# A change to a kernel

A Trainium2 kernel in Tile. Each change is traced through the code before it is run; then its result is given, and at the end why.

## The inputs

From the reference program:

~~~python
D_MODEL = 1024
BATCH = 1
SEQ = 512
DEPTH = 1
HEAD_DIM = 64
NSA_HEADS = D_MODEL // 2 // HEAD_DIM
NSA_KV_GROUPS = 2
CMP_BLOCK = 32
CMP_STRIDE = 16
CMP_HIDDEN = 256
SEL_BLOCK = 64
SEL_TOPN = 16
NSA_WINDOW = 512
SWA_HEADS = D_MODEL // 2 // HEAD_DIM
SWA_KV_HEADS = 2
SWA_WINDOW = 128
REL_BUCKETS = 32
REL_MAX_DIST = 128
MEM_LEN = 256
XATTN_HEADS = 4
XATTN_HEAD_DIM = D_MODEL // XATTN_HEADS
D_FF = ((8 * D_MODEL // 3 + 127) // 128) * 128
NSA_WIDTH = NSA_HEADS * HEAD_DIM
NSA_KV_WIDTH = NSA_KV_GROUPS * HEAD_DIM
SWA_WIDTH = SWA_HEADS * HEAD_DIM
SWA_KV_WIDTH = SWA_KV_HEADS * HEAD_DIM
IN_WIDTH = NSA_WIDTH + 6 * NSA_KV_WIDTH + 3 * NSA_HEADS + SWA_WIDTH + 2 * SWA_KV_WIDTH + 2 * D_MODEL
Q_BLOCK = 128
EPS = 1e-6
NEG_INF = -1e30
FORCE = 1e4
kernel_name = 'hybrid_nsa_swa_sink_macaron_layer'
~~~

The reference program's inputs, by name, type and shape:

~~~text
x: float32 [1, 512, 1024]
mem: float32 [1, 256, 1024]
norm_ffn1: float32 [1, 1024]
w1_gate: float32 [1, 1024, 2816]
w1_up: float32 [1, 1024, 2816]
w1_down: float32 [1, 2816, 1024]
norm_mix: float32 [1, 1024]
w_in: float32 [1, 1024, 4120]
cmp_pe_k: float32 [1, 32, 64]
cmp_w1_k: float32 [1, 2048, 256]
cmp_w2_k: float32 [1, 256, 64]
cmp_pe_v: float32 [1, 32, 64]
cmp_w1_v: float32 [1, 2048, 256]
cmp_w2_v: float32 [1, 256, 64]
attn_sinks: float32 [1, 8]
rel_bias: float32 [32, 16]
w_up_a: float32 [1, 512, 1024]
w_up_b: float32 [1, 512, 1024]
w_out: float32 [1, 1024, 1024]
norm_xattn: float32 [1, 1024]
norm_mem: float32 [1, 1024]
w_xq: float32 [1, 1024, 1024]
w_xkv: float32 [1, 1024, 2048]
w_xo: float32 [1, 1024, 1024]
norm_ffn2: float32 [1, 1024]
w2_gate: float32 [1, 1024, 2816]
w2_up: float32 [1, 1024, 2816]
w2_down: float32 [1, 2816, 1024]
norm_final: float32 [1024]
~~~

## The kernel

This version passes the check below. Parts that the changes do not touch are left out, as marked.

~~~python
import math
from contextlib import ExitStack
import numpy as np
import concourse.bass as bass
import concourse.tile as tile
from concourse import mybir
from concourse._compat import with_exitstack
F32 = mybir.dt.float32
F32R = mybir.dt.float32r
AF = mybir.ActivationFunctionType
ALU = mybir.AluOpType
AX = mybir.AxisListType
PSUM = bass.MemoryType.PSUM
P = 128
D = 1024
S = 512
KT = D // P
NT = S // P
FF = 2816
FT = FF // P
MEM = 256
MT = MEM // P
NCMP = 31
EPS = 1e-6
NEG = -1e30
BIG = 3.0e38
SA = 912
FA = 1040
FB = 384
VC = 408
DOWN = (8, 8, 6)
OFF = (0, 128, 384, 768)
NB = 30
AHEAD = 40
LB = 3
PB = 3
STEP = 512
SCALE_V = (128, 512)
QA = 4
QB0 = 14
QB = 2
UP0 = 2
UPD = 2
WA = 27
SLOT_A = "STSffTSfPSTSfPTffPfP"
SLOT_B = "fSSfTTSfffPP"
GRP = ((0,), (1,), (2, 3))
@with_exitstack
def hybrid_layer(ctx: ExitStack, tc: tile.TileContext, a: dict):
    nc = tc.nc
    V, A, T = nc.vector, nc.scalar, nc.tensor
    g = ctx.enter_context(tc.tile_pool(name="g", bufs=1))
    ps = ctx.enter_context(tc.tile_pool(name="ps", bufs=1, space=PSUM))
    def bank(tag):
        n = {"d": 3, "s": 2, "t": 2, "o": 1}[tag]
        return ps.tile([P, 512], F32, tag=tag, name=f"ps_{tag}", bufs=n)
    def f32(ap):
        return ap.bitcast(F32)
    def big(dt, name):
        return g.tile([P, S], dt, tag="B", name=name, bufs=NB)
    def raw_tile():
        return g.tile([P, 1024], F32, tag="wr", name="wr", bufs=3)
    def split(h, l, src):
        A.activation(h, src, AF.Copy)
        V.tensor_sub(l, src, f32(h))
    def wpair():
        return (g.tile([P, 1024], F32R, tag="wh", name="wh", bufs=2),
                g.tile([P, 1024], F32R, tag="wl", name="wl", bufs=2))
    def wload(src, cols=1024):
        raw = raw_tile()
        nc.sync.dma_start(raw[:, :cols], src)
        h, l = wpair()
        with tc.high_priority(offset=AHEAD):
            for c in range(0, cols, STEP):
                e = min(cols, c + STEP)
                split(h[:, c:e], l[:, c:e], raw[:, c:e])
        return h, l
    def dense_steps(out, chunks, mh, ml, first=None):
        total = 3 * sum(n for _, n in chunks)
        i = k = 0
        for src, n in chunks:
            h, l = first or wload(src, n * P)
            for kk in range(n):
                c = slice(kk * P, (kk + 1) * P)
                for w, m in ((h, mh[k]), (h, ml[k]), (l, mh[k])):
                    yield T.matmul(out, w[:, c], m, start=i == 0, stop=i == total - 1)
                    i += 1
                k += 1
    def dense(*args):
        for _ in dense_steps(*args):
            pass
    x = [big(F32, f"x{k}") for k in range(KT)]
    def load_x(k):
        nc.sync.dma_start(x[k], a["x"][k * P:(k + 1) * P, :])
    raw0 = [raw_tile(), raw_tile()]
    src0 = [a["w1_gate"][0], a["w1_up"][0]]
    gains = g.tile([P, 6 * KT], F32, name="gains")
    nc.scalar.dma_start(gains, a["gains"])
    def load_w(i, c0, c1):
        nc.sync.dma_start(raw0[i][:, c0:c1], src0[i][:, c0:c1])
    load_w(0, 0, 256)
    load_x(0)
    load_w(1, 0, 256)
    load_x(1)
    load_w(0, 256, 1024)
    load_x(2)
    load_w(1, 256, 1024)
    for k in range(3, KT):
        load_x(k)
    ident = g.tile([P, P], F32, name="ident")
    nc.gpsimd.dma_start(ident, a["ident"])
    ones = g.tile([P, 1], F32, name="ones")
    V.memset(ones, 1.0)
    xh = [g.tile([P, S], F32R, name=f"xh{k}") for k in range(KT)]
    xl = [g.tile([P, S], F32R, name=f"xl{k}") for k in range(KT)]
    class Norm:
        def __init__(self, width, tag, nsq=1, tsq=None, tacc=None):
            self.tsq = tsq or ("sq" + tag, nsq)
            self.tacc = tacc or ("acc" + tag, 1)
            self.w = width
            self.n = width // P
            self.tag = tag
            self.acc = None
        def feed(self, pool, src):
            sq = pool.tile([P, self.w], F32, tag=self.tsq[0], name="sq", bufs=self.tsq[1])
            A.activation(sq[:, :self.w], src, AF.Square)
            if self.acc is None:
                self.acc = pool.tile([P, self.w], F32, tag=self.tacc[0], name="acc", bufs=self.tacc[1])
                V.tensor_copy(self.acc[:, :self.w], sq[:, :self.w])
            else:
                V.tensor_add(self.acc[:, :self.w], self.acc[:, :self.w], sq[:, :self.w])
        def sums(self):
            st = bank("t")
            for j in range(self.n):
                T.matmul(st[:, j:j + 1], self.acc[:, j * P:(j + 1) * P], ones, start=True, stop=True)
            return st
        def sums2(self, more, c0):
            st = bank("t")
            n = more.shape[1] // P
            for i, (src, o) in enumerate(((self.acc, c0), (more, 0))):
                for j in range(n):
                    T.matmul(st[:, j:j + 1], src[:, o + j * P:o + (j + 1) * P], ones,
                             start=i + j == 0, stop=i == 1, skip_group_check=True)
            return st
        def rstd(self, st, n):
            v = g.tile([P, NT], F32, tag="nv", name="nv", bufs=2)[:, :n]
            r = g.tile([P, NT], F32, tag="nr" + self.tag, name="nr", bufs=2)[:, :n]
            e = g.tile([P, NT], F32, tag="ne", name="ne", bufs=2)[:, :n]
            V.tensor_scalar(v, st[:, :n], 1.0 / D, EPS, op0=ALU.mult, op1=ALU.add)
            A.activation(e, v, AF.Sqrt)
            V.reciprocal(r, e)
            V.tensor_mul(e, r, v)
            V.scalar_tensor_tensor(e, e, -0.5, r, op0=ALU.mult, op1=ALU.mult)
            V.scalar_tensor_tensor(r, e, 1.5, r, op0=ALU.add, op1=ALU.mult)
            return r
        def finish(self):
            n = self.n
            r = self.rstd(self.sums(), n)
            bc = bank("t")
            for j in range(n):
                T.matmul(bc[:, j * P:(j + 1) * P], r[:, j:j + 1].to_broadcast([P, P]), ident,
                         start=True, stop=True)
            rb = g.tile([P, S], F32, tag="rb" + self.tag, name="rb", bufs=1)[:, :self.w]
            A.activation(rb, bc[:, :self.w], AF.Copy)
            self.r, self.rb = r, rb
            return self
    def gain(i, k):
        return gains[:, i * KT + k:i * KT + k + 1]
    def scale_split(h, l, src, gcol):
        A.activation(h, src, AF.Copy, scale=gcol)
        V.scalar_tensor_tensor(l, src, gcol, f32(h), op0=ALU.mult, op1=ALU.subtract)
    def ffn(pool, tag, rb, nrm, gi, first=None, hook=None, done=None):
        def act(n):
            return pool.tile([P, S], F32R, tag="act", name=n, bufs=2 * FT - (NB - KT))
        ah, al = [], []
        for f in range(FT):
            mk = act if 2 * f >= NB - KT else (lambda n: big(F32R, n))
            ah.append(mk("ah"))
            al.append(mk("al"))
            pg, pu = bank("d"), bank("d")
            fg, fu = first if first and f == 0 else (None, None)
            dense(pg, [(a[f"w{tag}_gate"][f], KT)], xh, xl, fg)
            t1 = pool.tile([P, S], F32, tag="t1", name="t1", bufs=2)
            V.tensor_mul(t1, pg, rb())
            s1 = pool.tile([P, S], F32, tag="s1", name="s1", bufs=2)
            A.activation(s1, t1, AF.Silu)
            V.tensor_mul(s1, s1, rb())
            dense(pu, [(a[f"w{tag}_up"][f], KT)], xh, xl, fu)
            ac = pool.tile([P, S], F32, tag="ac", name="ac", bufs=2)
            V.tensor_mul(ac, pu, s1)
            split(ah[f], al[f], ac)
            if hook:
                hook(f)
        for m in range(KT):
            pd = bank("d")
            src = a[f"w{tag}_down"][m]
            ch, o = [], 0
            for n in DOWN:
                ch.append((src[:, o * P:(o + n) * P], n))
                o += n
            if done and m == KT - 1:
                for c0 in (0, S // 2):
                    c = slice(c0, c0 + S // 2)
                    dense(pd[:, :S // 2], ch, [t[:, c] for t in ah], [t[:, c] for t in al])
                    V.scalar_tensor_tensor(x[m][:, c], pd[:, :S // 2], 0.5, x[m][:, c], op0=ALU.mult, op1=ALU.add)
                    done(m, c0)
                    pd = bank("d") if c0 == 0 else None
                continue
            dense(pd, ch, ah, al)
            V.scalar_tensor_tensor(x[m], pd, 0.5, x[m], op0=ALU.mult, op1=ALU.add)
            if done:
                done(m)
                continue
            scale_split(xh[m], xl[m], x[m], gain(gi, m))
            nrm.feed(pool, x[m])
    fa_d = tc.dram_tile([8, FA], F32, name="fa_d")
    fb_d = tc.dram_tile([8, FB], F32, name="fb_d")
    fa_r = tc.dram_tile([8, P, FA], F32, name="fa_r")
    fb_r = tc.dram_tile([8, P, FB], F32, name="fb_r")
    x_d = tc.dram_tile([KT, P, S], F32, name="x_d")
    with tc.tile_pool(name="f1", bufs=1, reuse_waits="tile") as pool:
        first = [wpair(), wpair()]
        def part(i, c0, c1):
            h, l = first[i]
            split(h[:, c0:c1], l[:, c0:c1], raw0[i][:, c0:c1])
        part(0, 0, 256)
        for k in range(KT):
            scale_split(xh[k], xl[k], x[k], gain(0, k))
            if k < 3:
                part(*((1, 0, 256), (0, 256, 1024), (1, 256, 1024))[k])
        n1 = Norm(S, "x", 3)
        for k in range(KT):
            n1.feed(pool, x[k])
        n1.finish()
        tb = {}
        def tables(f):
            if f == 0:
                tb["rel"] = pool.tile([33, 16], F32, name="rel")
                tb["oh32"] = pool.tile([P, FA + FB], F32, name="oh32")
                nc.gpsimd.dma_start(tb["rel"], a["rel"])
                nc.gpsimd.dma_start(tb["oh32"], a["oh"])
            if f != 5:
                return
            rel, oh32 = tb["rel"], tb["oh32"]
            rr = pool.tile([P, 16], F32R, name="rr")
            oh = pool.tile([P, FA + FB], F32R, name="oh")
            V.memset(rr.bitcast(F32), 0.0)
            A.activation(rr[:33], rel, AF.Copy)
            V.tensor_sub(rr[64:97], rel, f32(rr[:33]))
            A.activation(oh, oh32, AF.Copy)
            fa = pool.tile([8, FA], F32, name="fa")
            fb = pool.tile([8, FB], F32, name="fb")
            for dst, c0, w, hs in ((fa, 0, FA, slice(0, 8)), (fb, FA, FB, slice(8, 16))):
                for c in range(0, w, 512):
                    n = min(512, w - c)
                    b = bank("t")
                    T.matmul(b[:8, :n], rr[:, hs], oh[:, c0 + c:c0 + c + n], start=True, stop=True)
                    V.tensor_copy(dst[:, c:c + n], b[:8, :n])
            nc.gpsimd.dma_start(fa_d, fa)
            nc.gpsimd.dma_start(fb_d, fb)
            nc.gpsimd.dma_start(fa_r, fa_d.unsqueeze(1).to_broadcast([8, P, FA]))
            nc.gpsimd.dma_start(fb_r, fb_d.unsqueeze(1).to_broadcast([8, P, FB]))
        n2 = Norm(S, "x", 3)
        ffn(pool, "1", lambda: n1.rb, n2, 1, first, tables)
        for k in range(KT):
            nc.gpsimd.dma_start(x_d[k], x[k])
        n2.finish()
    rb, rs = n2.rb, n2.r
    n3 = Norm(S, "x", tsq=("q32", 1), tacc=("osw", 1))
    with tc.tile_pool(name="mix", bufs=1, reuse_waits="tile") as mp:
        def tmp(tag, n=1, dt=F32):
            return mp.tile([P, S], dt, tag=tag, name=tag, bufs=n)
        def small(name, w=4, n=3):
            return mp.tile([P, w], F32, tag="sm" + name, name=name, bufs=n)
        def ltile():
            return mp.tile([P, 1280], F32, tag="L", name="L", bufs=LB)
        def win(i):
            return [(a["w_in"][i], KT)]
        sinks = mp.tile([P, 8], F32, name="sinks")
        nc.gpsimd.dma_start(sinks, a["sinks"].to_broadcast([P, 8]))
        nsink = mp.tile([P, 8], F32, name="nsink")
        V.tensor_scalar(nsink, sinks, -1.0, None, op0=ALU.mult)
        rowm = mp.tile([P, 1], F32, name="rowm")
        nc.gpsimd.dma_start(rowm, a["rowm"])
        hr = mp.tile([P, NT], F32, name="hr")
        V.tensor_scalar(hr, rs, 0.5, None, op0=ALU.mult)
        cst = ltile()
        pe, w2k, w2v, zero = cst[:, :64], cst[:, 64:320], cst[:, 320:448], cst[:, 448:576]
        nc.gpsimd.dma_start(pe, a["pe"])
        nc.gpsimd.dma_start(w2k, a["w2k"])
        nc.gpsimd.dma_start(w2v, a["w2v"])
        V.memset(zero, 0.0)
        vcs = [[mp.tile([P, P], F32R, name=f"vcs{gg}{i}") for i in range(2)] for gg in range(2)]
        fh = [big(F32R, "fh").rearrange("p (j c) -> p j c", c=P) for _ in range(4)]
        fl = [big(F32R, "fl").rearrange("p (j c) -> p j c", c=P) for _ in range(4)]
        def compress_in(kind):
            pj = bank("d")
            dense(pj, win(kind), xh, xl)
            c32 = tmp("q32")
            V.tensor_mul(c32, pj, rb)
            cv = c32.rearrange("p (n s) -> p n s", s=16)
            for b in range(2):
                f = big(F32, "F")
                nc.gpsimd.memset(f, 0.0)
                f = f.rearrange("p (j g n) -> p j g n", g=2, n=32)
                for par in range(2):
                    for gg in range(2):
                        src = cv[gg * 64:(gg + 1) * 64, b:b + NCMP, par::2].rearrange("p n j -> p j n")
                        pv = pe[gg * 64:(gg + 1) * 64, kind * 32 + (par != gg) * 16 + b * 8:][:, :8]
                        V.tensor_add(f[par * 64:(par + 1) * 64, :, gg, :NCMP], src,
                                     pv.unsqueeze(2).to_broadcast([64, 8, NCMP]))
                f = f.rearrange("p j g n -> p j (g n)")
                for c in range(2):
                    o = slice(kind * 64, kind * 64 + 64)
                    split(fh[2 * b + c][:, :, o], fl[2 * b + c][:, :, o], f[:, 4 * c:4 * c + 4, :])
        def compress_mlp(between):
            ph = bank("s")
            for c in range(8):
                h, l = wload(a["cw1"][c])
                for jl in range(2):
                    jp = 2 * c + jl
                    mh, ml = fh[jp // 4][:, jp % 4, :], fl[jp // 4][:, jp % 4, :]
                    wc = slice(jl * 512, jl * 512 + 512)
                    for z, (w, m) in enumerate(((h, mh), (h, ml), (l, mh))):
                        T.matmul(ph, m, w[:, wc], start=jp == 0 and z == 0, stop=jp == 15 and z == 2)
                if c in between:
                    between[c]()
# ... lines 328 to 331 left out
            V.tensor_mul(u, hx, hx)
            V.tensor_scalar(u, u, 0.044715, 1.0, op0=ALU.mult, op1=ALU.add)
            V.tensor_mul(u, u, hx)
            A.activation(u, u, AF.Tanh, scale=math.sqrt(2.0 / math.pi))
            V.scalar_tensor_tensor(hx, u, 1.0, hx, op0=ALU.add, op1=ALU.mult)
            V.tensor_scalar(hx, hx, 0.5, None, op0=ALU.mult)
            b = bank("t")
# ... lines 339 to 360 left out
        def wide(n):
            return mp.tile([P, 544], F32R, tag="kks", name=n, bufs=4)
        def keys(i, mk=None, c0=0):
            pj = bank("d")
            dense(pj, win(i), xh, xl)
# ... lines 366 to 396 left out
        gsig = mp.tile([P, 24, NT], F32, name="gsig")
        vst = [mp.tile([P, 6, 2, 64], F32R, name=f"vst{i}") for i in range(NT)]
# ... lines 399 to 404 left out
        V.tensor_scalar(gsig, gsig, 0.5, 0.5, op0=ALU.mult, op1=ALU.add)
# ... lines 406 to 420 left out
        def spread(pt, n):
            h = tmp("pth", PB, F32R)
            l = tmp("ptl", PB, F32R)
            A.activation(h[:, :n], pt[:, :n], AF.Copy)
            V.tensor_sub(l[:, :n], pt[:, :n], f32(h[:, :n]))
            return h, l
        def gather(po, o32, gg):
            own = slice(gg * 64, gg * 64 + 64)
            oth = slice(64 - gg * 64, 128 - gg * 64)
            t = tmp("osw")
            A.activation(t[own], po[oth], AF.Copy)
            V.tensor_add(o32[own], po[own], t[own])
        def pvmm(po, cols, w, h, l, src, start=False):
            T.matmul(po[:, cols], w, h[:, src], start=start, stop=False, skip_group_check=True)
            T.matmul(po[:, cols], w, l[:, src], start=False, stop=False, skip_group_check=True)
        def score(out, q, i, kk, ks):
            tk = slice(i * P, (i + 1) * P)
            first = T.matmul(out, q[:, tk], kk[0][:, ks], start=True, stop=False)
            T.matmul(out, q[:, tk], kk[1][:, ks], start=False, stop=True)
            return first
        def scale_rows(sl, r):
            if sl.shape[1] in SCALE_V:
                V.tensor_scalar(sl, sl, r, None, op0=ALU.mult)
            else:
                A.activation(sl, sl, AF.Copy, scale=r)
        def head_a(h, q):
            gg = h // 4
            hd = {}
            def start(br):
                if br:
                    hd["strip"] = mp.tile([P, SA], F32, tag="strA", name="strA", bufs=2)
                    fap = fa_r[h, 0, 127:127 + SA]
                    nc.gpsimd.dma_start(hd["strip"], bass.AP(fap.tensor, fap.offset, [[FA - 1, P], [1, SA]]))
                else:
                    hd["lc"] = mp.tile([P, NT, 32], F32, tag="lc", name="lc", bufs=2)
                hd[br] = ltile(), small("ms"), small("ss")
            def cadd(i, src):
                c = 31 + (3 - i) * P
                V.tensor_add(hd["lc"][:, i, :], src, hd["strip"][:, c:c + 497:16])
# ... lines 460 to 479 left out
            def norm(br):
                L, ms, ss = hd[br]
                r = small("r")
                V.reciprocal(r, ss)
                V.tensor_mul(r, r, gsig[:, (br + 1) * 8 + h, :])
                for i in (0, 1, 2, 3):
                    scale_rows(L[:, OFF[i]:OFF[i] + (i + 1) * P], r[:, i:i + 1])
            def cmp_norm():
# ... lines 488 to 499 left out
                c2 = hd["c2"] = mp.tile([P, 256], F32R, tag="c2", name="c2", bufs=1)
                cz = c2.rearrange("p (a z i) -> p a z i", a=2, z=2)
                split(cz[:, :, 0, :], cz[:, :, 1, :], lc.rearrange("p (a i) n -> p a (i n)", a=2))
            def turn(br, g):
                if br and g == 0:
                    hd["po"] = bank("o")
                pt = bank("t")
                if g == 3:
                    for pr in range(2):
                        T.transpose(pt[:, pr * P:(pr + 1) * P], f32(hd["c2"][:, pr * P:(pr + 1) * P]), ident)
                    ph = tmp("pth", PB, F32R)
                    A.activation(ph[:, :256], pt[:, :256], AF.Copy)
                    hd["pt", br, g] = ph, None
                    return
                L = hd[br][0]
                c = 0
                for s in GRP[g]:
                    for i in range(s, NT):
                        T.transpose(pt[:, c:c + P], L[:, OFF[i] + s * P:OFF[i] + (s + 1) * P], ident)
                        c += P
                hd["pt", br, g] = spread(pt, c)
# ... lines 521 to 535 left out
            def unit(br):
                ss = [lambda: (start(br), rows(br, 3))] + [lambda i=i: rows(br, i) for i in (2, 1, 0)]
                ss.append(lambda: (norm(br), None if br else cmp_norm()))
                n = 3 if br else 4
                return (ss, [lambda g=g: turn(br, g) for g in range(n)],
                        [lambda g=g: values(br, g) for g in range(n)],
                        None if br else lambda o32: gather(hd["po"], o32, gg))
            return [unit(1), unit(0)]
        def head_b(h, q):
            gg = h // 4
            hd = {}
            def part(i):
                return hd["L"][:, i * 256 + (P if i == 0 else 0):(i + 1) * 256]
            def start():
                hd["strip"] = mp.tile([P, 256], F32, tag="strB", name="strB", bufs=2)
                fap = fb_r[h, 0, 127:127 + 256]
                nc.gpsimd.dma_start(hd["strip"], bass.AP(fap.tensor, fap.offset, [[FB - 1, P], [1, 256]]))
                hd["L"], hd["ms"], hd["ss"] = ltile(), small("ms"), small("ss")
            def rows(pr):
                sp = bank("s")
                two = []
                for i in (2 * pr, 2 * pr + 1):
                    c = (i % 2) * 256
                    lo = P if i == 0 else 0
                    o = sp[:, c + lo:c + 256]
                    score(o, q, i, kkb[gg], slice(max(i - 1, 0) * P, (i + 1) * P))
                    two.append((i, lo, o))
                for i, lo, o in two:
                    V.tensor_tensor_reduce(part(i), o, hd["strip"][:, lo:], -1.0, BIG, ALU.add, ALU.min,
                                           hd["ms"][:, i:i + 1])
# ... lines 566 to 579 left out
            def turn(g):
                if g == 0:
                    hd["po"] = bank("o")
                pt = bank("t")
                c = 0
                for s in grps[g]:
                    for i in range(s, min(s + 2, NT)):
                        o = i * 256 + (P if i == s else 0)
                        T.transpose(pt[:, c:c + P], hd["L"][:, o:o + P], ident)
                        c += P
                hd["pt", g] = spread(pt, c)
            def values(g):
                ph, pl = hd["pt", g]
                c = 0
                for s in grps[g]:
                    n = min(256, S - s * P)
                    pvmm(hd["po"], slice(s * P, s * P + n), vst[s][:, 4 + gg].rearrange("p z d -> p (z d)"),
                         ph, pl, slice(c, c + n), start=s == 0)
                    c += n
# ... lines 599 to 602 left out
        def gate(ab, m):
            pj = bank("d")
            yield from dense_steps(pj, win((13, 21)[ab] + m), xh, xl)
            t = big(F32, "gate")
            V.tensor_mul(t, pj, rb)
            A.activation(t, t, AF.Tanh, scale=0.5)
            gt[ab, m] = t
        def up(which, m0, oh, ol, then):
            h, l = wload(a[which][m0 // 2])
            for mm in range(2):
                pj = bank("d")
                n = 0
                for k in range(4):
                    c = slice((mm * 4 + k) * P, (mm * 4 + k + 1) * P)
                    for w, m in ((h, oh[k]), (h, ol[k]), (l, oh[k])):
                        yield T.matmul(pj, w[:, c], m, start=n == 0, stop=n == 11)
                        n += 1
                then(m0 + mm, pj)
        def up_a(m, pj):
            V.scalar_tensor_tensor(gt[0, m], gt[0, m], 1.0, pj, op0=ALU.add, op1=ALU.mult)
        oah, oal, obh, obl = [], [], [], []
        def run(steps):
            for _ in steps:
                pass
# ... lines 627 to 633 left out
        def pull(n):
            end = made["n"] + n
            while made["n"] < end and rest:
                mm = next(rest[0], None)
                if mm is None:
                    rest.pop(0)
                    continue
                made["n"] += 1
                made["last"] = mm
# ... lines 643 to 649 left out
        def unit(u):
            j, z, h, k = units[u]
            if (j, z) not in heads:
                while 5 + j not in qs:
                    pull(1)
                heads[j, z] = (head_a if j < 4 else head_b)(h, qs[5 + j][z])
            return heads[j, z][k]
# ... lines 657 to 693 left out
        def up_b(m, pj):
            t = tmp("zg", 2)
            V.scalar_tensor_tensor(t, gt[1, m], 1.0, pj, op0=ALU.add, op1=ALU.mult)
            V.tensor_add(t, t, gt[0, m])
            mh[m], ml[m] = big(F32R, "mh"), big(F32R, "ml")
            split(mh[m], ml[m], t)
# ... lines 700 to 727 left out
    with tc.tile_pool(name="xa", bufs=1, reuse_waits="tile") as xp:
        def halves(n):
            out = []
            for k in range(0, KT, 2):
                t = big(F32R, n)
                out += [t[:, :MEM], t[:, MEM:]]
            return out
        def tmp(tag, n=1, dt=F32):
            return xp.tile([P, S], dt, tag=tag, name=tag, bufs=n)
# ... lines 737 to 745 left out
        for f in range(2):
            pj = [bank("d") for _ in range(MT)]
            for c in range(4):
                h, l = wload(a["w_xv"][f, c])
                for kk in range(2):
                    k = 2 * c + kk
                    w = slice(kk * 512, kk * 512 + 512)
                    for t in range(MT):
                        tk = slice(t * P, (t + 1) * P)
                        for z, (m, ww) in enumerate(((gh, h), (gh, l), (gl, h))):
                            T.matmul(pj[t], m[k][:, tk], ww[:, w], start=k == 0 and z == 0,
                                     stop=k == KT - 1 and z == 2)
            for t in range(MT):
                v32 = tmp("tmp", 3)
                V.tensor_scalar(v32, pj[t], nm.r[:, t:t + 1], None, op0=ALU.mult)
                split(vh[t][f], vl[t][f], v32)
        oh = [(big(F32R, "oh") if k < 4 else tmp("o", 8, F32R)) for k in range(KT)]
        ol = [(big(F32R, "ol") if k < 4 else tmp("o", 8, F32R)) for k in range(KT)]
        def xq(hd):
            out = []
            for dt in range(2):
                pj = bank("d")
                dense(pj, [(a["w_xq"][2 * hd + dt], KT)], xh, xl)
                q32 = tmp("tmp", 3)
                V.scalar_tensor_tensor(q32, pj, 1.0 / 16, n3.rb, op0=ALU.mult, op1=ALU.mult)
                h = tmp("xqh", 4, F32R)
                l = tmp("xql", 4, F32R)
                split(h, l, q32)
                out.append((h, l))
            return out
        def xscores(hd, q):
            L = xp.tile([P, NT, MEM], F32, tag="xL", name="xL", bufs=2)
            ss = xp.tile([P, NT], F32, tag="xs", name="xs", bufs=2)
            mx = xp.tile([P, NT], F32, tag="xm", name="xm", bufs=2)
            for i in range(NT):
                sp = bank("s")[:, :MEM]
                tk = slice(i * P, (i + 1) * P)
                n = 0
                for dt in range(2):
                    k = 2 * hd + dt
                    for m, w in ((q[dt][0], kh[k]), (q[dt][0], kl[k]), (q[dt][1], kh[k])):
                        T.matmul(sp, m[:, tk], w, start=n == 0, stop=n == 5)
                        n += 1
                V.tensor_reduce(mx[:, i:i + 1], sp, axis=AX.X, op=ALU.max, negate=True)
                A.activation(L[:, i, :], sp, AF.Exp, bias=mx[:, i:i + 1], accum_out=ss[:, i:i + 1])
            r = xp.tile([P, NT], F32, tag="xr", name="xr", bufs=2)
            V.reciprocal(r, ss)
            for i in range(NT):
                V.tensor_scalar(L[:, i, :], L[:, i, :], r[:, i:i + 1], None, op0=ALU.mult)
            return L
        def xvalues(hd, L):
            pts = []
            for t in range(MT):
# ... lines 799 to 802 left out
                l = tmp("xpl", 4, F32R)
                split(h, l, pt)
                pts.append((h, l))
            for dt in range(2):
                po = bank("o")
                n = 0
                c = slice((hd % 2) * 256 + dt * P, (hd % 2) * 256 + (dt + 1) * P)
                for t in range(MT):
                    for w, m in ((vh, pts[t][0]), (vh, pts[t][1]), (vl, pts[t][0])):
                        T.matmul(po, w[t][hd // 2][:, c], m, start=n == 0, stop=n == 5)
                        n += 1
                split(oh[2 * hd + dt], ol[2 * hd + dt], po)
        qn = xq(0)
        for hd in range(4):
            q = qn
            if hd < 3:
                qn = xq(hd + 1)
            xvalues(hd, xscores(hd, q))
        n4 = Norm(S, "x")
        for m in range(KT):
            pj = bank("d")
            dense(pj, [(a["w_xo"][m], KT)], oh, ol)
            V.tensor_add(x[m], pj, x[m])
            scale_split(xh[m], xl[m], x[m], gain(3, m))
            n4.feed(xp, x[m])
        n4.finish()
    n5 = Norm(S, "x", 3)
    with tc.tile_pool(name="f2", bufs=1, reuse_waits="tile") as pool:
        gx = []
        halves = [[], []]
        def turn(half, i, ks):
            if len(halves[half]) <= i:
                halves[half].append(bank(("ssot", "ddds")[half][i]))
            for k in ks:
                c = (k - 4 * half) * P
                T.transpose(halves[half][i][:, c:c + P], gx[k][:, i * P:(i + 1) * P], ident)
        def finish(c0):
            c = slice(c0, c0 + S // 2)
            tiles = range(c0 // P, c0 // P + 2)
            m = KT - 1
            sq = pool.tile([P, S // 2], F32, tag="sqx", name="sq", bufs=3)
            A.activation(sq, x[m][:, c], AF.Square)
            V.tensor_scalar(gx[m][:, c], x[m][:, c], gain(4, m), None, op0=ALU.mult)
            for i in tiles:
                turn(1, i, range(4, m))
            st = n5.sums2(sq, c0)
            for i in tiles:
                turn(1, i, (m,))
            r = n5.rstd(st, 2)
            for i in tiles:
                o = pool.tile([P, D], F32, tag="out", name="out", bufs=2)
                rr = r[:, i % 2:i % 2 + 1]
                A.activation(o[:, :512], halves[0][i], AF.Copy, scale=rr)
                V.tensor_scalar(o[:, 512:], halves[1][i], rr, None, op0=ALU.mult)
                if c0:
                    nc.scalar.dma_start(a["out"][i * P:(i + 1) * P, :512], o[:, :512])
                    nc.sync.dma_start(a["out"][i * P:(i + 1) * P, 512:], o[:, 512:])
                else:
                    (nc.sync if i % 2 else nc.scalar).dma_start(a["out"][i * P:(i + 1) * P, :], o)
        def done(m, c0=0):
            if c0 == 0:
                gx.append(pool.tile([P, S], F32, tag=("t1", "t1", "s1", "s1", "ac", "ac", "t1", "t1")[m],
                                    name="gx", bufs=2))
            if m == KT - 1:
                finish(c0)
                return
            A.activation(gx[m], x[m], AF.Copy, scale=gain(4, m))
            n5.feed(pool, x[m])
            if m == 3:
                for i in range(NT):
                    turn(0, i, range(4))
        ffn(pool, "2", lambda: n4.rb, n5, None, done=done)
OUT = (S, D)
def _tiles(w):
    kk, n = w.shape
    return np.ascontiguousarray(
        w.reshape(kk // P, P, n // P, P).transpose(2, 1, 0, 3).reshape(n // P, P, kk))
def _buckets():
    d = np.arange(S)
    dm = np.maximum(d, 1).astype(np.float32)
    large = 16 + (np.log(dm / np.float32(16)) / np.float32(math.log(128 / 16)) * np.float32(16)).astype(np.int32)
    large = np.minimum(large, 31)
    return np.where(d < 16, d, large)
def _onehot(width, top, limit):
    bk = _buckets()
    oh = np.zeros((33, width), np.float32)
    for c in range(width):
        d = top - c
        oh[bk[d] if 0 <= d < limit else 32, c] = 1.0
    return oh
def _layout(inp):
    f = {k: np.asarray(v) for k, v in inp.items()}
    out = {}
    out["x"] = f["x"][0].T
# ... lines 897 to 899 left out
    for t in "12":
        out[f"w{t}_gate"] = _tiles(f[f"w{t}_gate"][0])
        out[f"w{t}_up"] = _tiles(f[f"w{t}_up"][0])
        out[f"w{t}_down"] = _tiles(f[f"w{t}_down"][0])
    w = f["w_in"][0]
    def pair(c0):
        return np.concatenate(
            [w[:, c0 + hd * 64:c0 + hd * 64 + 64] for j in range(4) for hd in (j, 4 + j)], axis=1)
    cols = [w[:, 512:640], w[:, 640:768], w[:, 768:896], w[:, 1024:1152], w[:, 1816:1944],
            pair(0), pair(1304), w[:, 2072:3096], w[:, 3096:4120]]
# ... lines 910 to 913 left out
    for n in "kv":
        p = f[f"cmp_pe_{n}"][0].reshape(16, 2, 64)
        pes.append(p.transpose(1, 2, 0).reshape(P, 16))
        pes.append(p[:, ::-1].transpose(1, 2, 0).reshape(P, 16))
    out["pe"] = np.concatenate(pes, axis=1)
    w1 = np.concatenate([f[f"cmp_w1_{n}"][0].reshape(8, 2, P, 256) for n in "kv"], axis=3)
# ... lines 920 to 923 left out
    out["sinks"] = f["attn_sinks"].reshape(1, 8)
    out["rel"] = np.concatenate([f["rel_bias"], np.full((1, 16), NEG, np.float32)], axis=0)
    for n, s in (("wua", "w_up_a"), ("wub", "w_up_b")):
        r = f[s][0].reshape(2, 4, 64, D).transpose(1, 0, 2, 3).reshape(S, D)
# ... lines 928 to 935 left out
    out["ident"] = np.eye(P, dtype=np.float32)
    oh = np.concatenate([_onehot(FA, 511, S), _onehot(FB, 255, 128)], axis=1)
    gap = np.zeros((31, FA + FB), np.float32)
    out["oh"] = np.concatenate([oh, gap, oh, gap], axis=0)
    out["rowm"] = (np.arange(P) >= 31).astype(np.float32).reshape(P, 1)
    return {k: np.ascontiguousarray(v) for k, v in out.items()}
def kernel(**inputs):
    import concourse.bacc as _bacc
    import concourse.tile as _tile
    from concourse.bass_utils import run_bass_kernel_spmd as _run
    nc = _bacc.Bacc("TRN2", target_bir_lowering=False, num_devices=1)
    arrays, aps = {}, {}
    for name, v in _layout(inputs).items():
        arrays[f"in_{name}_dram"] = v
        aps[name] = nc.dram_tensor(f"in_{name}_dram", v.shape, F32, kind="ExternalInput").ap()
    aps["out"] = nc.dram_tensor("out_0_dram", OUT, F32, kind="ExternalOutput").ap()
# ... lines 952 to 956 left out
~~~

## The check

Each version is built for the chip and then run in the instruction-level simulator with its race detector on. The run must end, and the outputs must be finite and agree with the reference within bounds. A version can fail by a data race, a semaphore race, a deadlock, NaN or inf, wrong values, a read of memory that it has not written, or a refusal by the build. The simulator fills memory that was never written with NaN and refuses most reads of bytes that still belong to an earlier tile. Tile gives a tile its slot at its first write; tiles of one tag take their slots in the order in which the code first writes them, while other ready work may be reordered; a deadlock over slots is found when the kernel is built. The race detector takes semaphore waits and drains, with what follows from them, as order. Queue order serves between TensorE's matmuls and transposes, except in the row-tile case below; on another engine it does not order a compute instruction's write after an earlier compute instruction's read, whatever the distance. It also counts as data races, when nothing orders them, two engines on one PSUM bank and 32-partition quadrant, reads included; two matmuls from different row tiles of one tiling mode into one bank and quadrant; and two Pool instructions in which different Q7 cores both read or both write the same 16 partitions, the cores being counted from each operand's start partition. A wait on an engine's compute instruction covers its earlier compute instructions. Most reads of SBUF or PSUM bytes last written under another tensor's name are refused, padding included.

## Change 1, to the kernel above

~~~diff
--- before.py
+++ after.py
@@ -30,7 +30,10 @@
 VC = 408
 DOWN = (8, 8, 6)
 OFF = (0, 128, 384, 768)
-NB = 30
+NB = 46
+NE = 23
+NSTD = 4
+NEARLY = 4
 AHEAD = 40
 LB = 3
 PB = 3
@@ -44,6 +47,7 @@
 WA = 27
 SLOT_A = "STSffTSfPSTSfPTffPfP"
 SLOT_B = "fSSfTTSfffPP"
+TB = ((0, 512), (512, 512), (1024, 400))
 GRP = ((0,), (1,), (2, 3))
 @with_exitstack
 def hybrid_layer(ctx: ExitStack, tc: tile.TileContext, a: dict):
@@ -111,8 +115,8 @@
     nc.gpsimd.dma_start(ident, a["ident"])
     ones = g.tile([P, 1], F32, name="ones")
     V.memset(ones, 1.0)
-    xh = [g.tile([P, S], F32R, name=f"xh{k}") for k in range(KT)]
-    xl = [g.tile([P, S], F32R, name=f"xl{k}") for k in range(KT)]
+    xh = [big(F32R, f"xh{k}") for k in range(KT)]
+    xl = [big(F32R, f"xl{k}") for k in range(KT)]
     class Norm:
         def __init__(self, width, tag, nsq=1, tsq=None, tacc=None):
             self.tsq = tsq or ("sq" + tag, nsq)
@@ -169,50 +173,232 @@
     def scale_split(h, l, src, gcol):
         A.activation(h, src, AF.Copy, scale=gcol)
         V.scalar_tensor_tensor(l, src, gcol, f32(h), op0=ALU.mult, op1=ALU.subtract)
-    def ffn(pool, tag, rb, nrm, gi, first=None, hook=None, done=None):
-        def act(n):
-            return pool.tile([P, S], F32R, tag="act", name=n, bufs=2 * FT - (NB - KT))
-        ah, al = [], []
-        for f in range(FT):
-            mk = act if 2 * f >= NB - KT else (lambda n: big(F32R, n))
-            ah.append(mk("ah"))
-            al.append(mk("al"))
+    def ffn(pool, tag, nrm_in, gin, nrm, gi, first=None, hook=None, done=None):
+        def ext(name, dt=F32):
+            return pool.tile([P, S], dt, tag="E", name=name, bufs=NE)
+        wsrc = {"g": a[f"w{tag}_gate"], "u": a[f"w{tag}_up"]}
+        act, ah, al = [None] * FT, [None] * FT, [None] * FT
+        def act_split(f):
+            ah[f], al[f] = (big(F32R, n) if f < 15 else ext(n, F32R) for n in ("ah", "al"))
+            split(ah[f], al[f], act[f])
+        blk = {n: [None, None] for n in ("b11", "b21", "b22", "n1", "t3", "n2", "t4")}
+        def halves(t):
+            return t.rearrange("p (j c) -> p j c", j=2)
+        def prepare(i):
+            ys = []
+            for k0 in (2 * i, 2 * i + 4):
+                y = pool.tile([P, 1024], F32, tag="S", name="y", bufs=3)
+                for j in range(2):
+                    V.scalar_tensor_tensor(y[:, j * S:(j + 1) * S], x[k0 + j], gain(gin, k0 + j), nrm_in.rb,
+                                           op0=ALU.mult, op1=ALU.mult)
+                ys.append(halves(y))
+            yt, yb = ys
+            ta, tb_, ba, bb = yt[:, :, :256], yt[:, :, 256:], yb[:, :, :256], yb[:, :, 256:]
+            sums = {n: big(F32, n + "s") for n in ("n1", "t3", "n2", "t4")}
+            v = {n: halves(t) for n, t in sums.items()}
+            V.tensor_sub(v["n1"], ta, tb_)
+            V.tensor_sub(v["t3"], bb, tb_)
+            V.scalar_tensor_tensor(v["n2"], v["n1"], -1.0, bb, op0=ALU.mult, op1=ALU.subtract)
+            V.scalar_tensor_tensor(v["t4"], v["n2"], -1.0, ba, op0=ALU.mult, op1=ALU.subtract)
+            for n, src in (("b11", ta), ("b21", ba), ("b22", bb)):
+                h, l = big(F32R, n), big(F32R, n)
+                A.activation(halves(h), src, AF.Copy)
+                V.tensor_sub(halves(l), src, halves(f32(h)))
+                blk[n][i] = h, l
+            for n in ("t3", "t4", "n2", "n1"):
+                h, l = ext(n, F32R), ext(n, F32R)
+                split(h, l, sums[n])
+                blk[n][i] = h, l
+        for f in range(NSTD):
             pg, pu = bank("d"), bank("d")
             fg, fu = first if first and f == 0 else (None, None)
-            dense(pg, [(a[f"w{tag}_gate"][f], KT)], xh, xl, fg)
-            t1 = pool.tile([P, S], F32, tag="t1", name="t1", bufs=2)
-            V.tensor_mul(t1, pg, rb())
-            s1 = pool.tile([P, S], F32, tag="s1", name="s1", bufs=2)
+            dense(pg, [(wsrc["g"][f], KT)], xh, xl, fg)
+            t1 = ext("t1")
+            V.tensor_mul(t1, pg, nrm_in.rb)
+            s1 = ext("s1")
             A.activation(s1, t1, AF.Silu)
-            V.tensor_mul(s1, s1, rb())
-            dense(pu, [(a[f"w{tag}_up"][f], KT)], xh, xl, fu)
-            ac = pool.tile([P, S], F32, tag="ac", name="ac", bufs=2)
-            V.tensor_mul(ac, pu, s1)
-            split(ah[f], al[f], ac)
+            V.tensor_mul(s1, s1, nrm_in.rb)
+            dense(pu, [(wsrc["u"][f], KT)], xh, xl, fu)
+            act[f] = big(F32, "act")
+            V.tensor_mul(act[f], pu, s1)
             if hook:
                 hook(f)
-        for m in range(KT):
-            pd = bank("d")
-            src = a[f"w{tag}_down"][m]
+            if f in (0, 1):
+                prepare(f)
+        pairs = [(w, f) for f in range(NSTD, FT, 2) for w in "gu"]
+        NQ = len(pairs)
+        q_ = [dict() for _ in range(NQ)]
+        def load(q):
+            w, f = pairs[q]
+            d = q_[q]
+            w = wsrc[w]
+            d["r1"] = raw_tile()
+            nc.sync.dma_start(d["r1"], w[f])
+            d["s"] = pool.tile([P, 1024], F32, tag="S", name="s31", bufs=3)
+            s31 = halves(d["s"])
+            o = w[f + 1]
+            nc.sync.dma_start(s31, bass.AP(o.tensor, o.offset, [[1024, P], [0, 2], [1, 512]]))
+            o = w[f]
+            nc.gpsimd.dma_start(s31, bass.AP(o.tensor, o.offset, [[1024, P], [P * 1024 + 512, 2], [1, 512]]),
+                                accum_op=ALU.add)
+        def load2(q):
+            w, f = pairs[q]
+            q_[q]["r2"] = pool.tile([P, 1024], F32, tag="R2", name="r2", bufs=1)
+            nc.sync.dma_start(q_[q]["r2"][:, 512:], wsrc[w][f + 1][:, 512:])
+        def hl(tag_, n):
+            return tuple(pool.tile([P, n], F32R, tag=tag_ + z, name=tag_ + z, bufs=1) for z in "hl")
+        def s2(q):
+            d = q_[q]
+            d["s2"] = ext("s2")
+            V.tensor_add(d["s2"], d["s"][:, 512:], d["r1"][:, :512])
+        def s4(q):
+            d = q_[q]
+            V.tensor_add(d["r2"][:, :512], d["s2"], d["r1"][:, 512:])
+        def h1(q):
+            d = q_[q]
+            d["h1"] = wpair()
+            split(*d["h1"], d["r1"])
+        def h2(q):
+            d = q_[q]
+            h, l = d["h2"] = hl("h2", 1024)
+            split(h[:, :512], l[:, :512], d["s"][:, :512])
+            split(h[:, 512:], l[:, 512:], d["s2"])
+        def h3(q):
+            d = q_[q]
+            d["h3"] = hl("h3", 512)
+            split(*d["h3"], d["s"][:, 512:])
+        def h4(q):
+            d = q_[q]
+            d["h4"] = hl("h4", 1024)
+            split(*d["h4"], d["r2"])
+        def product(out, w, c0, n, start=False):
+            i = 0
+            for k in range(4):
+                c = slice(c0 + k * P, c0 + (k + 1) * P)
+                bh, bl = (t[:, k % 2 * 256:k % 2 * 256 + 256] for t in blk[n][k // 2])
+                for ww, m in ((w[0], bh), (w[0], bl), (w[1], bh)):
+                    T.matmul(out, ww[:, c], m, start=start and i == 0, stop=i == 11, skip_group_check=True)
+                    i += 1
+        def join_b(q):
+            d = q_[q]
+            d["c2"] = ext("c2")
+            V.tensor_add(d["c2"][:, 256:], d["g"][:, 256:], d["p7"])
+        def join_a(q):
+            d = q_[q]
+            V.tensor_add(d["c2"][:, :256], d["x"], d["p7"])
+            w, f = pairs[q]
+            if w == "g":
+                d["sg1"] = ext("sg")
+                A.activation(d["sg1"], d["c2"], AF.Silu, scale=-1.0)
+            else:
+                act[f + 1] = big(F32, "act")
+                V.scalar_tensor_tensor(act[f + 1], d["c2"], -1.0, q_[q - 1]["sg1"],
+                                       op0=ALU.mult, op1=ALU.mult)
+        def out_g(q):
+            d = q_[q]
+            w, f = pairs[q]
+            if w == "g":
+                d["sg0"] = ext("sg")
+                A.activation(d["sg0"], d["g"], AF.Silu)
+            else:
+                act[f] = big(F32, "act")
+                V.tensor_mul(act[f], d["g"], q_[q - 1]["sg0"])
+        load(0)
+        load(1)
+        load2(0)
+        for _ in range(2):
+            t = bank("s")
+            T.matmul(t, xh[0][:, :P], xl[0], start=True, stop=True, skip_group_check=True)
+        s2(0)
+        h1(0)
+        h2(0)
+        early = list(range(NEARLY))
+        for q in range(NQ + 1):
+            d = q_[q] if q < NQ else None
+            e = q_[q - 1] if q else None
+            if d:
+                x_, g_ = bank("d")[:, :256], bank("s")
+                d["x"], d["g"] = x_, g_
+                product(x_, d["h1"], 0, "b11", True)
+                A.activation(g_[:, :256], x_, AF.Copy)
+                h3(q)
+                if q + 2 < NQ:
+                    load(q + 2)
+                if q + 1 < NQ:
+                    s2(q + 1)
+                p7 = bank("o")[:, :256]
+                product(p7, d["h2"], 0, "t3", True)
+                t = ext("p7")[:, :256]
+                A.activation(t, p7, AF.Copy)
+                d["p7"] = t
+                if q + 1 < NQ:
+                    h1(q + 1)
+            if e:
+                join_b(q - 1)
+                product(e["x"], e["h4"], 512, "t4")
+                join_a(q - 1)
+            if d:
+                s4(q)
+                product(x_, d["h2"], 512, "n2")
+                A.activation(g_[:, 256:], x_, AF.Copy)
+                if q + 1 < NQ:
+                    h2(q + 1)
+                product(g_[:, :256], d["h1"], 512, "b21")
+            if e:
+                product(e["g"][:, 256:], e["h4"], 0, "b22")
+                out_g(q - 1)
+            if d:
+                h4(q)
+                if q + 1 < NQ:
+                    load2(q + 1)
+                if early:
+                    act_split(early.pop(0))
+                product(g_[:, 256:], d["h3"], 0, "n1")
+        def chunks(m):
             ch, o = [], 0
             for n in DOWN:
-                ch.append((src[:, o * P:(o + n) * P], n))
+                ch.append((a[f"w{tag}_down"][m][:, o * P:(o + n) * P], n))
                 o += n
+            return ch
+        def finish_m(m, pd):
+            V.scalar_tensor_tensor(x[m], pd, 0.5, x[m], op0=ALU.mult, op1=ALU.add)
+            if done:
+                done(m)
+            else:
+                nrm.feed(pool, x[m])
+        two = [bank("d"), bank("d")]
+        o = 0
+        for c, n in enumerate(DOWN):
+            ws = [wload(*(lambda z: (z[0], z[1] * P))(chunks(m)[c])) for m in range(2)]
+            for f in range(o, o + n):
+                if ah[f] is None:
+                    act_split(f)
+            for m in range(2):
+                h, l = ws[m]
+                for kk in range(n):
+                    cc = slice(kk * P, (kk + 1) * P)
+                    f = o + kk
+                    for z, (w, v) in enumerate(((h, ah[f]), (h, al[f]), (l, ah[f]))):
+                        T.matmul(two[m], w[:, cc], v, start=f == 0 and z == 0, stop=f == FT - 1 and z == 2)
+            o += n
+        for m in range(2):
+            finish_m(m, two[m])
+        for m in range(2, KT):
+            pd = bank("d")
             if done and m == KT - 1:
                 for c0 in (0, S // 2):
                     c = slice(c0, c0 + S // 2)
-                    dense(pd[:, :S // 2], ch, [t[:, c] for t in ah], [t[:, c] for t in al])
+                    dense(pd[:, :S // 2], chunks(m), [t[:, c] for t in ah], [t[:, c] for t in al])
                     V.scalar_tensor_tensor(x[m][:, c], pd[:, :S // 2], 0.5, x[m][:, c], op0=ALU.mult, op1=ALU.add)
                     done(m, c0)
                     pd = bank("d") if c0 == 0 else None
                 continue
-            dense(pd, ch, ah, al)
-            V.scalar_tensor_tensor(x[m], pd, 0.5, x[m], op0=ALU.mult, op1=ALU.add)
-            if done:
-                done(m)
-                continue
-            scale_split(xh[m], xl[m], x[m], gain(gi, m))
-            nrm.feed(pool, x[m])
+            dense(pd, chunks(m), ah, al)
+            finish_m(m, pd)
+        if not done:
+            for m in range(KT):
+                xh[m], xl[m] = big(F32R, f"xh{m}"), big(F32R, f"xl{m}")
+                scale_split(xh[m], xl[m], x[m], gain(gi, m))
     fa_d = tc.dram_tile([8, FA], F32, name="fa_d")
     fb_d = tc.dram_tile([8, FB], F32, name="fb_d")
     fa_r = tc.dram_tile([8, P, FA], F32, name="fa_r")
@@ -228,7 +414,7 @@
             scale_split(xh[k], xl[k], x[k], gain(0, k))
             if k < 3:
                 part(*((1, 0, 256), (0, 256, 1024), (1, 256, 1024))[k])
-        n1 = Norm(S, "x", 3)
+        n1 = Norm(S, "x", tsq=("E", NE), tacc=("E", NE))
         for k in range(KT):
             n1.feed(pool, x[k])
         n1.finish()
@@ -236,32 +422,33 @@
         def tables(f):
             if f == 0:
                 tb["rel"] = pool.tile([33, 16], F32, name="rel")
-                tb["oh32"] = pool.tile([P, FA + FB], F32, name="oh32")
                 nc.gpsimd.dma_start(tb["rel"], a["rel"])
-                nc.gpsimd.dma_start(tb["oh32"], a["oh"])
-            if f != 5:
+                for i, (c0, n) in enumerate(TB):
+                    tb[i] = big(F32, "oh32")
+                    nc.gpsimd.dma_start(tb[i][:, :n], a["oh"][:, c0:c0 + n])
+            if f != 1:
                 return
-            rel, oh32 = tb["rel"], tb["oh32"]
+            rel = tb["rel"]
             rr = pool.tile([P, 16], F32R, name="rr")
-            oh = pool.tile([P, FA + FB], F32R, name="oh")
             V.memset(rr.bitcast(F32), 0.0)
             A.activation(rr[:33], rel, AF.Copy)
             V.tensor_sub(rr[64:97], rel, f32(rr[:33]))
-            A.activation(oh, oh32, AF.Copy)
-            fa = pool.tile([8, FA], F32, name="fa")
-            fb = pool.tile([8, FB], F32, name="fb")
-            for dst, c0, w, hs in ((fa, 0, FA, slice(0, 8)), (fb, FA, FB, slice(8, 16))):
-                for c in range(0, w, 512):
-                    n = min(512, w - c)
+            for i, (c0, n) in enumerate(TB):
+                oh = big(F32R, "oh")
+                A.activation(oh[:, :n], tb[i][:, :n], AF.Copy)
+                for lo, hi, hs, dst, base in ((0, FA, slice(0, 8), fa_d, 0), (FA, FA + FB, slice(8, 16), fb_d, FA)):
+                    e0, e1 = max(c0, lo), min(c0 + n, hi)
+                    if e0 >= e1:
+                        continue
                     b = bank("t")
-                    T.matmul(b[:8, :n], rr[:, hs], oh[:, c0 + c:c0 + c + n], start=True, stop=True)
-                    V.tensor_copy(dst[:, c:c + n], b[:8, :n])
-            nc.gpsimd.dma_start(fa_d, fa)
-            nc.gpsimd.dma_start(fb_d, fb)
+                    T.matmul(b[:8, :e1 - e0], rr[:, hs], oh[:, e0 - c0:e1 - c0], start=True, stop=True)
+                    t = big(F32, "fab")
+                    V.tensor_copy(t[:8, :e1 - e0], b[:8, :e1 - e0])
+                    nc.gpsimd.dma_start(dst[:, e0 - base:e1 - base], t[:8, :e1 - e0])
             nc.gpsimd.dma_start(fa_r, fa_d.unsqueeze(1).to_broadcast([8, P, FA]))
             nc.gpsimd.dma_start(fb_r, fb_d.unsqueeze(1).to_broadcast([8, P, FB]))
-        n2 = Norm(S, "x", 3)
-        ffn(pool, "1", lambda: n1.rb, n2, 1, first, tables)
+        n2 = Norm(S, "x", tsq=("E", NE), tacc=("E", NE))
+        ffn(pool, "1", n1, 0, n2, 1, first, tables)
         for k in range(KT):
             nc.gpsimd.dma_start(x_d[k], x[k])
         n2.finish()
@@ -826,7 +1013,7 @@
             scale_split(xh[m], xl[m], x[m], gain(3, m))
             n4.feed(xp, x[m])
         n4.finish()
-    n5 = Norm(S, "x", 3)
+    n5 = Norm(S, "x", tsq=("E", NE), tacc=("E", NE))
     with tc.tile_pool(name="f2", bufs=1, reuse_waits="tile") as pool:
         gx = []
         halves = [[], []]
@@ -840,7 +1027,7 @@
             c = slice(c0, c0 + S // 2)
             tiles = range(c0 // P, c0 // P + 2)
             m = KT - 1
-            sq = pool.tile([P, S // 2], F32, tag="sqx", name="sq", bufs=3)
+            sq = pool.tile([P, S], F32, tag="E", name="sq", bufs=NE)[:, :S // 2]
             A.activation(sq, x[m][:, c], AF.Square)
             V.tensor_scalar(gx[m][:, c], x[m][:, c], gain(4, m), None, op0=ALU.mult)
             for i in tiles:
@@ -850,7 +1037,7 @@
                 turn(1, i, (m,))
             r = n5.rstd(st, 2)
             for i in tiles:
-                o = pool.tile([P, D], F32, tag="out", name="out", bufs=2)
+                o = pool.tile([P, D], F32, tag="S", name="out", bufs=3)
                 rr = r[:, i % 2:i % 2 + 1]
                 A.activation(o[:, :512], halves[0][i], AF.Copy, scale=rr)
                 V.tensor_scalar(o[:, 512:], halves[1][i], rr, None, op0=ALU.mult)
@@ -861,8 +1048,7 @@
                     (nc.sync if i % 2 else nc.scalar).dma_start(a["out"][i * P:(i + 1) * P, :], o)
         def done(m, c0=0):
             if c0 == 0:
-                gx.append(pool.tile([P, S], F32, tag=("t1", "t1", "s1", "s1", "ac", "ac", "t1", "t1")[m],
-                                    name="gx", bufs=2))
+                gx.append(big(F32, "gx"))
             if m == KT - 1:
                 finish(c0)
                 return
@@ -871,7 +1057,7 @@
             if m == 3:
                 for i in range(NT):
                     turn(0, i, range(4))
-        ffn(pool, "2", lambda: n4.rb, n5, None, done=done)
+        ffn(pool, "2", n4, 3, n5, None, done=done)
 OUT = (S, D)
 def _tiles(w):
     kk, n = w.shape
~~~

### Trace

1. The diff, hunk by hunk.
 - Constants: `NB` 30→46, new `NE`=23, `NSTD`, `NEARLY`, `TB`.
 - `xh`, `xl` become tiles of tag B.
 - `ffn`: 4 standard tiles, then 18 two-by-two block products (`load` to `out_g`). New tags are E(23), S(3), R2(1), and h2, h3, h4 (1 each). PSUM tags are d, s, o. The down projection handles m=0,1 jointly; `xh`/`xl` are reallocated at the end when `done` is absent.
 - `n1`, `n2`, `n5` put sq and acc in E.
 - `tables`: tag B tiles in three column pieces, direct stores to `fa_d`/`fb_d`.
 - f2: `gx` from B, `out` from S, `sq` from E.

2. Space in f1, bytes per partition.
 - g: B 46·2048=94208; wr 12288; wh and wl 16384; gains 192; ident 512; ones 32; nv, ne and nr (two norm tags) about 256; rb for x and for a memory norm 4096. Sum 127968.
 - f1: E 47104; S 12288; R2 4096; h2 8192; h3 4096; h4 8192; rel and rr 128. Sum 84096.
 - Total 212064, against about 212,800 (about 208 KiB in the Trainium skill's SBUF page). It fits by about 750 bytes, if the unseen lines add nothing to g. In mix and xa the 16 extra B slots replace the 16 removed `xh`/`xl` tiles, so their totals do not move.

3. Tag B, first ffn.
 - x 8 and xh/xl 16 give 24. f=0: act 25, three tb 28, `prepare(0)` adds 4 sums and 6 block tiles: 38, then 34 after the sums go. f=1: act 35, oh and fab pass through, tb is freed: 32. `prepare(1)`: 42, then 38. After f=3: 40.
 - The last `xh` reader is the pair of `bank("s")` matmuls. Then 24 remain: x 8, blocks 12, acts 4.
 - Does the loop overflow? `act_split` of four tiles nets +1 each, and 16 acts arrive while all twelve block tiles are still to be read: 8+12+16+8=44, before `act[21]` and `act[20]` at q=18. This is under 46.
 - Then the blocks die and the last two acts arrive: 34. Splits f=4..14 net +1: before f=14 it is 44, plus 2 is 46, then 45. f=15..21 go to E, leaving 38. The second ffn adds eight `gx`, but each `x` is last read in its `done` and the first four `gx` at m=3, so it stays near 39. In the first ffn the new `xh`/`xl` tiles wait only on matmuls earlier in the code. No cycle.

4. Tag E.
 - The t3, t4, n2, n1 blocks are 4·2·2=16, leaving 7.
 - Even q≥2 is worst: s2(q), p7(q−1), sg1, sg0, then s2(q+1), p7(q), c2(q−1): 7 exactly. `join_a` then frees c2, p7 and sg1. Odd q starts with s2 and p7 only; s2(q+1), p7(q), c2, sg1 make 6.
 - After the loop, 14 split tiles plus acc and sq fit.

5. Other tags.
 - wr: `load(q+2)` meets r1(q), r1(q+1): three of three; `s4(q)` frees the oldest. S: `h3(q)` precedes `load(q+2)`, so at most three are held.
 - R2: `load2(q+1)` follows `h4(q)`. h4 is rewritten after the `"b22"` product of q−1, h2(q+1) after the `"n2"` product, h3(q) after the previous `"n1"`.
 - wpair holds h1(q) and h1(q+1). Every wait points to earlier code, so the build finds no cycle.
 - PSUM: d holds x(q−1), x(q); s holds g(q−1), g(q); o is copied out by `A.activation(t, p7, AF.Copy)` before the next trip.

6. Do the weights combine correctly? Write A11|A12 for `w[f]`, A21|A22 for `w[f+1]`.
 - The first DMA writes A21 twice. The accumulating one adds offset 0 (A11) and offset 128·1024+512 (A22). So s = A11+A21 | A21+A22.
 - s2 = A11+A21+A22. r2 = A11+A12+A21+A22 | A22.
 - The accumulate is issued from gpsimd, the only queue the Trainium skill allows for it in "DMA: Bandwidth & Descriptors". It overlaps the first DMA's bytes, so Tile makes it wait. The source repeats, the destination does not.

7. Right operands: n1=B11−B12, t3=B22−B12, n2=B12−B11−B22, t4=B11−B12+B22−B21.
 - g left: A11B11+A12B21 = C11.
 - x after n2: U = A11B12−A11B22+(A21+A22)(B12−B11−B22).
 - g right: U+(A21+A22)n1+r2·B22 = A11B12+A12B22 = C12.
 - `join_b` reads g right before the B22 product: adding (A11+A21)(B22−B12) leaves −A21B12−A22B22 = −C22.
 - `join_a`: U+A22·t4+p7 = −A21B11−A22B21 = −C21.
 - The signs are undone by `scale=-1.0` and by the −1.0 in `act[f + 1]`. The y tiles carry gain and `nrm_in.rb`, so no further scaling is owed. Block indices: y tile j of `prepare(i)` is k=2i+j, read as `blk[n][k // 2]` at column `k % 2 * 256`. They match, and gains 0 and 3 match `xh`.

8. PSUM written bits. `A.activation(g_[:, :256], x_, AF.Copy)` seeds g, and `"b21"`, `"n1"`, `"b22"` run with start=False. Is the seed added to or overwritten?
 - The Trainium skill's PSUM page says engine writes leave the bits alone, so a matmul must have set them. In the second ffn `xscores` last started at 256 columns of these banks, clearing the rest.
 - The two matmuls `T.matmul(t, xh[0][:, :P], xl[0], start=True...)` write all 512 columns of two consecutive s tiles. No later start=True in the loop touches tag s, so the bits persist over all 18 trips.
 - This needs the two tiles to take both slots. With two slots and consecutive allocations a rotation does; were the first released and its slot taken again, one bank could keep clear bits. The printed lines do not settle that.
 - x_ has its own start=True and its 256 bits stay set through `"n2"` and `"t4"`.

9. Engines and PSUM. `join_b`, `join_a`, `out_g` each take one PSUM input, p7 being the SBUF copy. ScalarE writes g_ as fp32. PE on one half of g_ and ScalarE or VectorE on the other share a bank, and Tile serializes a same-bank pair within a tensor. `skip_group_check` is set on every reopened group.

10. First writes. r2 is filled by `load2` and `s4`; c2 by both joins; only `t[:, :256]` of p7 is read. `tables`: pieces 0–512, 512–1024, 1024–1424; the last splits at 1040 into 16 columns for `fa_d` and 384 for `fb_d`. Only `[:, :n]` of oh and `[:8]` of fab are read; all 128 rows of `a["oh"]` exist. `fa_r` follows the pieces through the DRAM tile's dependencies.

11. Down projection. Two wloads per chunk use both wpair slots. `act_split` precedes each reader. m=0,1 start at f==0 and stop at f==21 in separate banks. `finish_m` feeds the norm; the `xh[m]` entries are replaced in the list that mix reads. In f2 `halves` for the transposes comes after s and o are free.

12. Left out: parts of `_layout`, `rows`, `values`, `queries`, `kernel` and others. They are not guessed at; the `xh` list they read keeps its role.

13. Weighing. No fault is established. The algebra closes and B, E, s, wr all fit, some exactly. The riskiest new access is the start=False accumulation onto ScalarE-written g_, closed by the two 512-column s matmuls, provided they land in both slots; otherwise wrong values would come. The margin of about 750 bytes is the next risk. The forecast is a pass.

Verdict before the run: it passes the check (chance of passing: 77 in 100).

### Result

The version passed the check. It also gave the right result on a Trainium2 chip.

## Why change 1 passed

A near version deadlocked:

~~~text
DeadlockException: Deadlock detected!
Tile al_3080 (needed by I-3082, InstTensorTensor from kernel.py::69) is waiting for a slot of tag 'B' of pool 'g' (bufs=46); all of that tag's slots are held by act_2719, ah_1090, ah_2895, ah_2899, ah_2903, ah_2907, ah_2975, ah_2979, ah_2983, ah_2987, ah_2991, ah_2995, ah_2999, ah_3003, ah_3071, ah_3075, ah_3079, ah_700, ah_830, ah_960, al_1091, al_2896, al_2900, al_2904, al_2908, al_2976, al_2980, al_2984, al_2988, al_2992, al_2996, al_3000, al_3004, al_3072, al_3076, al_701, al_831, al_961, x0_61, x1_62, x2_63, x3_64, x4_65, x5_66, x6_67, x7_68.
[cut]
~~~

From that version to this one:

~~~diff
--- before.py
+++ after.py
@@ -180,5 +180,5 @@
         act, ah, al = [None] * FT, [None] * FT, [None] * FT
         def act_split(f):
-            ah[f], al[f] = (big(F32R, n) if f < 19 else ext(n, F32R) for n in ("ah", "al"))
+            ah[f], al[f] = (big(F32R, n) if f < 15 else ext(n, F32R) for n in ("ah", "al"))
             split(ah[f], al[f], act[f])
         blk = {n: [None, None] for n in ("b11", "b21", "b22", "n1", "t3", "n2", "t4")}
@@ -1049,5 +1049,5 @@
         def done(m, c0=0):
             if c0 == 0:
-                gx.append(pool.tile([P, S], F32, tag="E", name="gx", bufs=NE))
+                gx.append(big(F32, "gx"))
             if m == KT - 1:
                 finish(c0)
~~~

Tag B is where it could most easily break. After the block loop it holds 8 `x` tiles, 18 `act` tiles and the 8 halves of the four early splits, 34 of 46. Each `act_split` into B takes two slots before its `V.tensor_sub` lets the `act` go, so it nets one. Before f=14 the count is 44, the pair makes 46, then 45 remain. `if f < 15 else ext(n, F32R)` stops there: f=15 to 21 go to E (14 tiles) and each frees an `act`, leaving 38. The eight `gx` tiles in the second `ffn` do not make 46 again: each `x` is last read in its `done`, and the first four `gx` at m=3.

The near version's `f < 19` shows what the line prevents. The holders named are 8 x, 19 `ah`, 18 `al` and one `act`: 46, with `al_3080` as the 47th. `act_2719`, likely `act[18]`, cannot leave until the subtraction that needs `al_3080` has run. The last three acts are not held, so their splits into E likely ran ahead; even so 47 slots are needed. The rule comes from the message and the check's text: a tile takes its slot at its first write, and a slot cycle is found at build.

The trace in hindsight. Step 3 decided it, with the peak of 46 at f=14; recounted, it holds. One count is false: step 8's "over all 18 trips". `range(NQ + 1)` makes 19 trips, and the last `"b22"` product runs at q=18. The conclusion there stands, as no start=True in that trip touches tag s.

The result settles step 8's open doubt for this build: the accumulation onto the ScalarE seed came out right in the simulator, and separately on the chip. It also settles step 2's margin of about 750 bytes, which rested on unseen lines adding nothing to g. Step 12 rests on left-out lines.

To carry over. When long-lived tiles are moved between two slot-limited tags, count both tags at the worst instant of a split, when the source and both halves are live, and again at the next user of the freed slots.
